# A change to a kernel

A Trainium2 kernel in Tile. Each change is traced through the code before it is run; then its result is given, and at the end why.

## The inputs

From the reference program:

~~~python
D_MODEL = 1024
BATCH = 1
SEQ = 256
DEPTH = 2
N_EVEN = (DEPTH + 1) // 2
N_ODD = DEPTH // 2
D_FF = 2816
RMS_EPS = 1e-6
MIX_WIDTH = D_MODEL
GMLP_WIDTH = MIX_WIDTH // 2
GMLP_GROUPS = 4
GMLP_GROUP_DIM = GMLP_WIDTH // GMLP_GROUPS
GMLP_CHUNK = 128
MOBA_WIDTH = MIX_WIDTH - GMLP_WIDTH
MOBA_HEAD_DIM = 128
MOBA_HEADS = MOBA_WIDTH // MOBA_HEAD_DIM
MOBA_BLOCK = 256
MOBA_TOPK = 3
MOBA_Q_CHUNK = 64
ROPE_THETA = 500000.0
ROT_DIM = MOBA_HEAD_DIM // 4
HYB_IN_WIDTH = 2 * GMLP_WIDTH + 3 * MOBA_WIDTH
CONV_WIDTH = 3
CONV_DIM = D_MODEL
NEG_INF = -1e30
kernel_name = 'hybrid_gmlp_moba_shortconv_macaron'
_drawn_inputs = setup_inputs
def setup_inputs(seed: int = 0) -> dict:
    key = jax.random.key(seed)
    ks = jax.random.split(key, 16)
    def nrm(k, shape, fan_in):
        return jax.random.normal(k, shape, jnp.float32) * (fan_in ** -0.5)
    def gain(k, shape):
        return 1.0 + 0.02 * jax.random.normal(k, shape, jnp.float32)
    return {
        'x': jax.random.normal(ks[0], (BATCH, SEQ, D_MODEL), jnp.float32),
        'positions': jnp.broadcast_to(jnp.arange(SEQ, dtype=jnp.int32)[None, :], (BATCH, SEQ)),
        'ffn_norm': gain(ks[1], (DEPTH, 2, D_MODEL)),
        'ffn_w_gate': nrm(ks[2], (DEPTH, 2, D_MODEL, D_FF), D_MODEL),
        'ffn_w_up': nrm(ks[3], (DEPTH, 2, D_MODEL, D_FF), D_MODEL),
        'ffn_w_down': nrm(ks[4], (DEPTH, 2, D_FF, D_MODEL), D_FF),
        'mix_norm': gain(ks[5], (DEPTH, D_MODEL)),
        'hyb_w_in': nrm(ks[6], (N_EVEN, D_MODEL, HYB_IN_WIDTH), D_MODEL),
        'gmlp_v_norm': gain(ks[7], (N_EVEN, GMLP_WIDTH)),
        'gmlp_w_s': nrm(ks[8], (N_EVEN, GMLP_GROUPS, GMLP_CHUNK, GMLP_CHUNK), GMLP_CHUNK),
        'gmlp_b_s': 1.0 + 0.1 * jax.random.normal(ks[9], (N_EVEN, GMLP_GROUPS, GMLP_CHUNK), jnp.float32),
        'hyb_w_out': nrm(ks[10], (N_EVEN, MIX_WIDTH, D_MODEL), MIX_WIDTH),
        'conv_w_in': nrm(ks[11], (N_ODD, D_MODEL, 3 * CONV_DIM), D_MODEL),
        'conv_w': nrm(ks[12], (N_ODD, CONV_WIDTH, CONV_DIM), CONV_WIDTH),
        'conv_w_out': nrm(ks[13], (N_ODD, CONV_DIM, D_MODEL), CONV_DIM),
        'final_norm': gain(ks[14], (D_MODEL,)),
    }
def setup_inputs(seed=0):
    import zlib
    import numpy as np
    out = dict(_drawn_inputs(seed))
    spreads = {}
    factors = {'ffn_norm': 2.903, 'gmlp_v_norm': 24.603, 'final_norm': 8.257, 'gmlp_b_s': 3.157}
    for name, (base, spread) in spreads.items():
        noise = np.random.default_rng([zlib.crc32(name.encode()), seed]).standard_normal(out[name].shape)
        drawn = base * np.exp(spread * noise) if base else spread * noise
        out[name] = jnp.asarray(drawn.astype(out[name].dtype))
    for name, factor in factors.items():
        out[name] = (out[name] * factor).astype(out[name].dtype)
    return out
~~~

## The kernel

This version passes the check below. Parts that the changes do not touch are left out, as marked.

~~~python
import math
from contextlib import ExitStack
import numpy as np
import concourse.bass as bass
import concourse.tile as tile
from concourse import mybir
from concourse._compat import with_exitstack
F32 = mybir.dt.float32
FR = mybir.dt.float32r
I32 = mybir.dt.int32
AF = mybir.ActivationFunctionType
ALU = mybir.AluOpType
AX = mybir.AxisListType
PSUM = bass.MemoryType.PSUM
P = 128
S = 256
NT = S // P
D = 1024
KB = D // P
FF = 2816
FB = FF // P
EPS = 1e-6
H = 4
HD = 128
HALF = 16
NEG = -1e30
RAW_BUFS = 5
HI_BUFS = 4
LO_BUFS = 4
AHEAD = 3
ORDER = "nnsnsnsnssnsnsnsnsnssnsssn"
class Item:
    def __init__(self, loads, split, sums=(), drop=None):
        self.loads, self.sums, self.split = loads, sums, split
        self.drop = [split] if drop is None else drop
class Weights:
    def __init__(self, nc, pool, items):
        self.nc, self.pool, self.items = nc, pool, items
        self.src = [load for item in items for load in item.loads]
        self.shapes = {name: tuple(src.shape) for name, src in self.src if src is not None}
        self.loaded = self.highs = self.lows = self.used = 0
        self.raw, self.parts, self.queue = {}, {}, []
        self.free = [f"raw{i}" for i in range(RAW_BUFS)]
    def load_piece(self, i, s, e):
        name, src = self.src[i]
        if name not in self.raw:
            tag = self.free.pop(0)
            shape = list(src.shape) if src is not None else [P, 4, 512]
            self.raw[name] = self.pool.tile(shape, F32, tag=tag, bufs=1, name="raw"), tag
            self.loaded = i + 1
        if src is not None:
            self.nc.sync.dma_start(self.raw[name][0][:, s:e], src[:, s:e])
    def load(self):
        while self.loaded < len(self.src) and self.free:
            src = self.src[self.loaded][1]
            self.load_piece(self.loaded, 0, 0 if src is None else src.shape[1])
    def tile(self, i):
        return self.raw[self.items[i].split][0]
    def part(self, i, tag):
        parts = self.parts.setdefault(i, {})
        if tag not in parts:
            parts[tag] = self.pool.tile(list(self.tile(i).shape), FR, tag=tag,
                                        bufs=HI_BUFS if tag == "whi" else LO_BUFS, name=f"{tag}{i}")
        return parts[tag]
    def sum(self, i):
        for dst, x, y, op in self.items[i].sums:
            self.nc.vector.tensor_tensor(self.raw[dst][0], self.raw[x][0], self.raw[y][0], op=op)
    def high(self, i, s, e):
        self.nc.scalar.activation(self.part(i, "whi")[:, s:e], self.tile(i)[:, s:e], AF.Copy)
        self.highs = i + 1
    def low(self, i, s, e):
        hi, lo, raw = self.part(i, "whi"), self.part(i, "wlo"), self.tile(i)
        self.nc.vector.tensor_tensor(lo[:, s:e], raw[:, s:e], hi[:, s:e].bitcast(F32), op=ALU.subtract)
        self.lows = i + 1
        if e == raw.shape[1]:
            for name in self.items[i].drop:
                self.free.append(self.raw.pop(name)[1])
            self.load()
    def afterwards(self, fn):
        self.queue.append(fn)
    def catch_up(self):
        n = min(len(self.items), self.used + AHEAD)
        while self.highs < n:
            self.sum(self.highs)
            self.high(self.highs, 0, self.tile(self.highs).shape[1])
        self.flush(min(len(self.items), self.used + AHEAD - 1))
    def flush(self, n=None):
        while self.lows < (self.highs if n is None else n):
            self.low(self.lows, 0, self.tile(self.lows).shape[1])
        queue, self.queue = self.queue, []
        for fn in queue:
            fn()
    def next(self, later=False):
        i = self.used
        self.used += 1
        if not later:
            self.catch_up()
        parts = self.parts.pop(i)
        return parts["whi"], parts["wlo"]
@with_exitstack
def block_kernel(ctx: ExitStack, tc: tile.TileContext, a, out):
    nc = tc.nc
    const = ctx.enter_context(tc.tile_pool(name="const", bufs=1))
    wpool = ctx.enter_context(tc.tile_pool(name="w", bufs=1))
    act = ctx.enter_context(tc.tile_pool(name="act", bufs=1))
    psum = ctx.enter_context(tc.tile_pool(name="psum", bufs=1, space=PSUM))
    ctx.enter_context(tc.manual_schedule())
    turns = {"ps": 0, "m": 0}
    def ps(i=None):
        if i is None:
            i = turns["ps"] = (turns["ps"] + 1) % 3
        return psum.tile([P, 2, 512], F32, tag=f"ps{i}", bufs=1, name="ps")
    def misc(i=None):
        if i is None:
            i = turns["m"] = (turns["m"] + 1) % 2
        return psum.tile([P, 512], F32, tag=f"m{i}", bufs=1, name="misc")
    def cols(w):
        return w.rearrange("(kb p) c -> p kb c", p=P)
    names = iter(range(1 << 20))
    def chunk(src):
        name = next(names)
        return Item([(name, src)], name)
    def plain_unit(g, u, c):
        for w in (g, u):
            for k in range(0, KB, 4):
                yield chunk(w[:, k:k + 4, c])
    def sum_unit(g, u, c):
        b11, b12, b21, b22, t = (next(names) for _ in range(5))
        lo, hi = slice(0, 4), slice(4, 8)
        yield Item([(b11, g[:, lo, c])], b11, drop=[])
        yield Item([(b12, u[:, lo, c]), (t, None)], t, [(t, b11, b12, ALU.subtract)])
        yield Item([(b22, u[:, hi, c])], b11, [(b12, b12, b22, ALU.add), (b11, b11, b12, ALU.subtract)], drop=[])
        yield Item([], b22)
        yield Item([], b12)
        yield Item([(b21, g[:, hi, c])], b21, drop=[])
        yield Item([], b11, [(b11, b11, b21, ALU.add)], drop=[b11, b21])
    def unit_cols(j):
        return slice(256 + j * 512, 256 + (j + 1) * 512)
    def ffn_items(l, s, natural):
# ... lines 140 to 142 left out
        plain = (i for j in (0, 2, 4) for i in plain_unit(g, u, unit_cols(j)))
        sums = (i for j in (1, 3) for i in sum_unit(g, u, unit_cols(j)))
        for c in ORDER:
            yield next(plain if c == "n" else sums)
        if natural:
            for c in range(2):
                for f in range(0, FB, 4):
                    yield chunk(d[:, f:min(f + 4, FB), c * 512:(c + 1) * 512])
        else:
            for dp in range(KB // 2):
                for f in range(0, FB, 8):
                    yield chunk(d[:, f:min(f + 8, FB), dp * 256:(dp + 1) * 256])
    def all_items():
        yield from ffn_items(0, 0, False)
        w = cols(a["hyb_w_in"][0])
        u = 0
        for c in (2, 3, 1, None, 4, None):
# ... lines 160 to 162 left out
            else:
                for k in range(0, KB, 4):
                    yield chunk(w[:, k:k + 4, c * 512:(c + 1) * 512])
        w = cols(a["hyb_w_out"][0])
# ... lines 167 to 178 left out
    W = Weights(nc, wpool, list(all_items()))
    ident = const.tile([P, P], F32, name="ident")
# ... lines 181 to 183 left out
    ones = const.tile([P, P], F32, name="ones")
    nc.vector.memset(ones, 1.0)
    causal = const.tile([P, NT * P], F32, name="causal")
# ... lines 187 to 189 left out
    warm = const.tile([P, 1], F32, name="warm")
    gains = {}
    def gain_rows(dma, sources):
        rows = act.tile([P, P], F32, tag="rows", bufs=2, name="rows")
# ... lines 194 to 198 left out
        def columns():
            m = misc(1)
            nc.tensor.transpose(m[:, :P], rows, ident)
            g = const.tile([P, r0], F32, name=f"gains_{sources[0][0]}")
            nc.vector.tensor_copy(g, m[:, :r0])
            c = 0
            for name, v in sources:
                gains[name] = g[:, c:c + v.shape[0]]
                c += v.shape[0]
        return columns
    def gain(name, i):
        return gains[name][:, i:i + 1]
    def mm_t(dst, w, x, start, stop):
        whi, wlo = w
        nc.tensor.matmul(dst, whi, x, start=start, stop=False, skip_group_check=True)
        nc.tensor.matmul(dst[:, :S], wlo, x[:, :S], start=False, stop=stop, skip_group_check=True)
    def mm_run(dst, ws, xs, start, stop):
        n = len(xs)
        for k in range(0, n, 2):
            for i in (k, k + 1):
                nc.tensor.matmul(dst, ws[i][0], xs[i], start=start and i == 0, stop=False, skip_group_check=True)
            for i in (k, k + 1):
                nc.tensor.matmul(dst[:, :S], ws[i][1], xs[i][:, :S], start=False, stop=stop and i == n - 1,
                                 skip_group_check=True)
    def mm_s(dst, w, x, start, stop):
        whi, wlo = w
        nc.tensor.matmul(dst[:, :S], whi, x[:, :S], start=start, stop=False, skip_group_check=True)
        nc.tensor.matmul(dst[:, :S], whi, x[:, S:], start=False, stop=False, skip_group_check=True)
        nc.tensor.matmul(dst[:, :S], wlo, x[:, :S], start=False, stop=stop, skip_group_check=True)
    def mm_n(dst, x, w, start, stop):
        (whi, wlo), (xhi, xlo) = w, x
        nc.tensor.matmul(dst, xhi, whi, start=start, stop=False, skip_group_check=True)
        nc.tensor.matmul(dst, xhi, wlo, start=False, stop=False, skip_group_check=True)
        nc.tensor.matmul(dst, xlo, whi, start=False, stop=stop, skip_group_check=True)
    def rsqrt(dst, src, scale, bias=EPS):
        n = src.shape[-1]
        def tmp(name, dtype=F32):
            return act.tile([P, n], dtype, tag=f"rs_{name}{n}", bufs=1, name=f"rs_{name}")
        v, h, q, z = tmp("v"), tmp("h", I32), tmp("q"), tmp("z")
        nc.vector.tensor_scalar(v, src, scale, bias, op0=ALU.mult, op1=ALU.add)
        nc.vector.tensor_scalar(h, v.bitcast(I32), 1, None, op0=ALU.logical_shift_right)
        nc.vector.tensor_scalar(h, h, -1.0, float(0x5F1FFFF9), op0=ALU.mult, op1=ALU.add)
        y = h.bitcast(F32)
        k = 0.375
        nc.vector.scalar_tensor_tensor(q, y, -0.703952253 * k, y, op0=ALU.mult, op1=ALU.mult)
        nc.vector.tensor_tensor(q, q, v, op=ALU.mult)
        nc.vector.scalar_tensor_tensor(z, q, 0.703952253 * 2.38924456 * k, y, op0=ALU.add, op1=ALU.mult)
        nc.vector.scalar_tensor_tensor(q, z, 1.0 / (k * k), z, op0=ALU.mult, op1=ALU.mult)
        nc.vector.tensor_tensor(q, q, v, op=ALU.mult)
        nc.vector.scalar_tensor_tensor(q, q, -10.0 / 3.0, q, op0=ALU.add, op1=ALU.mult)
        nc.vector.scalar_tensor_tensor(dst, q, 5.0, z, op0=ALU.add, op1=ALU.mult)
    def rsqrt_root(dst, src, scale, bias):
        v, q, y = (act.tile([P, 1], F32, tag=f"rr_{name}", bufs=1, name=f"rr_{name}") for name in "vqy")
        nc.scalar.activation(y, src, AF.Sqrt, scale=scale, bias=bias)
        nc.vector.tensor_scalar(v, src, scale, bias, op0=ALU.mult, op1=ALU.add)
        nc.vector.reciprocal(y, y)
        nc.vector.scalar_tensor_tensor(q, y, -0.5, y, op0=ALU.mult, op1=ALU.mult)
        nc.vector.tensor_tensor(q, q, v, op=ALU.mult)
        nc.vector.scalar_tensor_tensor(dst, q, 1.5, y, op0=ALU.add, op1=ALU.mult)
    def half(t, b):
        return t[:, b * S:(b + 1) * S]
    xT = [const.tile([P, 2 * S], F32, name=f"xT{c}") for c in range(KB // 2)]
    class Norm:
        def __init__(self, gain_of):
            self.gain_of = gain_of
            self.x = [None] * KB
            self.acc = act.tile([P, 2 * S], F32, tag="acc", bufs=1, name="acc")
            self.sums = self.rstd = self.rbc = None
        def parts(self, c, src):
            for b in range(2):
                d = 2 * c + b
                self.x[d] = act.tile([P, 2 * S], FR, tag=f"x{d}", name=f"x{d}")
                nc.scalar.activation(half(self.x[d], 0), half(src, b), AF.Copy, scale=self.gain_of(d))
            for b in range(2):
                d = 2 * c + b
                hi, lo = half(self.x[d], 0), half(self.x[d], 1)
                nc.vector.scalar_tensor_tensor(lo, half(src, b), self.gain_of(d), hi.bitcast(F32),
                                               op0=ALU.mult, op1=ALU.subtract)
        def squares(self, c):
            if c == 0:
                nc.scalar.activation(self.acc, xT[c], AF.Square)
            else:
                sq = act.tile([P, 2 * S], F32, tag="sq", bufs=1, name="sq")
                nc.scalar.activation(sq, xT[c], AF.Square)
                nc.vector.tensor_tensor(self.acc, self.acc, sq, op=ALU.add)
            if c == KB // 2 - 1:
                self.sums = act.tile([P, S], F32, tag="sums", bufs=1, name="sums")
                nc.vector.tensor_tensor(self.sums, half(self.acc, 0), half(self.acc, 1), op=ALU.add)
        def column(self):
            m = misc()
            for t in range(NT):
                nc.tensor.matmul(m[:, t:t + 1], self.sums[:, t * P:(t + 1) * P], ones[:, :1], start=True, stop=True)
            self.rstd = act.tile([P, NT], F32, tag="rstd", bufs=1, name="rstd")
            rsqrt(self.rstd, m[:, :NT], 1.0 / D)
        def broadcast(self):
            diag = act.tile([P, NT, P], F32, tag="diag", bufs=1, name="diag")
            for t in range(NT):
                nc.vector.tensor_scalar(diag[:, t], ident, self.rstd[:, t:t + 1], None, op0=ALU.mult)
            m = misc()
            nc.tensor.matmul(m[:, :S], ones, diag.rearrange("p t i -> p (t i)"), start=True, stop=True)
            self.rbc = act.tile([P, 1, S], F32, tag="rbc", bufs=1, name="rbc")
            nc.scalar.activation(self.rbc[:, 0], m[:, :S], AF.Copy)
            self.rbc2 = self.rbc.to_broadcast([P, 2, S])
    def residual(norm, y, scale):
        for c in y:
            for b in range(2):
                nc.vector.scalar_tensor_tensor(pair(xT[c]), y[c][:, :, b * S:(b + 1) * S], scale, pair(xT[c]),
                                               op0=ALU.mult, op1=ALU.add)
        for c in y:
            norm.parts(c, xT[c])
    def pair(t):
        return t.rearrange("p (b s) -> p b s", b=2)
    def big(name, dtype=F32):
        return act.tile([P, 2, 512], dtype, tag="h", bufs=11, name=name)
    def split(src, j, late=False):
        x = big(f"hx{j}", FR)
        hi, lo = x[:, :, :S], x[:, :, S:]
        nc.scalar.activation(hi, pair(src), AF.Copy)
        def low():
            nc.vector.tensor_tensor(lo, pair(src), hi.bitcast(F32), op=ALU.subtract)
        if late:
            W.afterwards(low)
        else:
            low()
        return [x[:, b] for b in range(2)]
    def copied(p, tag):
        r = act.tile([P, 2 * S], F32, tag=tag, bufs=2, name=tag)
        nc.scalar.activation(pair(r), p, AF.Copy)
        return r
    def added(p, tag):
        r = copied(p[:, :, S:], tag)
        nc.vector.tensor_tensor(pair(r), pair(r), p[:, :, :S], op=ALU.add)
        return r
    def by_token(x, row, tag):
        r = x if len(x.shape) == 2 else act.tile([P, 2 * S], F32, tag=tag, bufs=2, name=tag)
        nc.vector.tensor_tensor(pair(r), pair(x) if len(x.shape) == 2 else x, row.to_broadcast([P, 2, S]),
                                op=ALU.mult)
        return r
    def wcol(w, k, c):
        return w[0][:, k, c * P:(c + 1) * P], w[1][:, k, c * P:(c + 1) * P]
    def t_step(tiles, k, x, start, stop, mm=mm_t):
        for w, p in tiles:
            for b in range(2):
                mm(p[:, b], wcol(w, k, b), x, start, stop)
    def open_pairs(xs, order=range(KB), mm=mm_t):
        tiles = [(W.next(later=i > 0), ps()) for i in range(2)]
        W.flush(W.used + 1)
        order = list(order)
        for k in order:
            t_step(tiles, k, xs[k], k == order[0], k == order[-1], mm)
        return [p for _, p in tiles]
    def t_pair(xs, mid=None, mm=None):
        w, p = W.next(), ps()
        for b in range(2):
            if b and mid is not None:
                mid()
            if mm is None:
                mm_run(p[:, b], [wcol(w, k, b) for k in range(len(xs))], xs, True, True)
                continue
            for k in range(len(xs)):
                mm(p[:, b], wcol(w, k, b), xs[k], k == 0, k == len(xs) - 1)
        return p
    def out_projection(h, norm, order):
        ys = open_pairs(h, order)
        W.catch_up()
        residual(norm, dict(enumerate(ys)), 1.0)
        done = range(2)
        for c in range(2, KB // 2):
            y = t_pair(h)
            for d in done:
                norm.squares(d)
            residual(norm, {c: y}, 1.0)
            done = [c]
        norm.squares(c)
    class Sums:
        def __init__(self, norm):
            self.norm, self.parts = norm, []
        def gained(self):
            self.xg = [big(f"xg{k}").rearrange("p a (b s) -> p (a b) s", b=2) for k in range(2)]
            for d in range(KB):
                nc.scalar.activation(self.xg[d // 4][:, d % 4], half(xT[d // 2], d % 2), AF.Copy,
                                     scale=self.norm.gain_of(d))
            self.tmp = [big(f"xs{i}") for i in range(2)]
        def x(self, t, k):
            return self.xg[k][:, :, t * P:(t + 1) * P]
        def make(self, i):
            f = [self.tmp[j // 2][:, j % 2].rearrange("p (b i) -> p b i", b=4) for j in range(4)]
            if i == 0:
                nc.vector.tensor_tensor(f[0], self.x(1, 1), self.x(1, 0), op=ALU.subtract)
            elif i == 1:
                nc.vector.scalar_tensor_tensor(f[1], f[0], -1.0, self.x(0, 0), op0=ALU.mult, op1=ALU.subtract)
            elif i == 2:
                nc.vector.tensor_tensor(f[2], self.x(0, 1), f[1], op=ALU.add)
            else:
                nc.vector.tensor_tensor(f[3], self.x(1, 0), self.x(0, 0), op=ALU.subtract)
            r = big(f"xp{i}", FR)
            src = self.tmp[i // 2][:, i % 2]
            nc.scalar.activation(r[:, 0], src, AF.Copy)
            nc.vector.tensor_tensor(r[:, 1], src, r[:, 0].bitcast(F32), op=ALU.subtract)
            self.parts.append([[r[:, j, k * P:(k + 1) * P] for j in range(2)] for k in range(4)])
    room = {}
    def ffn(norm, nxt, hooks=None, opened=None):
        h = [None] * FB
        later = []
        def run_later():
            fn = later.pop(0) if later else None
            if fn is not None:
                fn()
        def gated(g, u):
            s, v = (by_token(x, norm.rbc, tag) for x, tag in ((g, "ev_g"), (u, "ev_u")))
            nc.scalar.activation(s, s, AF.Silu)
            nc.vector.tensor_tensor(v, s, v, op=ALU.mult)
            h[:2] = split(v, 0, True)
        def turned(v, f):
            def turn(q):
                m = misc(1)
                for b in range(2):
                    for t in range(NT):
                        o = (2 * q + b) * P
                        nc.tensor.transpose(m[:, b * S + t * P:b * S + (t + 1) * P], v[t][:, o:o + P], ident)
                h[f + 2 * q:f + 2 * q + 2] = split(m, f + 2 * q)
            later.extend([None, lambda: turn(0), None, lambda: turn(1)])
        def x_at(t, d):
            return tuple(half(norm.x[d], j)[:, t * P:(t + 1) * P] for j in range(2))
        def times(u, t, dst, src):
            nc.vector.scalar_tensor_tensor(dst, u, norm.rstd[:, t:t + 1], src, op0=ALU.mult, op1=ALU.mult)
        def silu(dst, g, t):
            nc.scalar.activation(dst, g, AF.Silu, scale=norm.rstd[:, t:t + 1])
        def plain(f):
            s = []
            for j in range(2):
                p = ps(1 + j)
                for i in range(2):
                    w = W.next()
                    for kk in range(4):
                        for t in range(NT):
                            mm_n(p[:, t], x_at(t, 4 * i + kk), (w[0][:, kk], w[1][:, kk]), i + kk == 0, i + kk == 4)
                    if i and j == 0:
                        for t in range(NT):
                            s.append(act.tile([P, 512], F32, tag="ev_g", bufs=2, name="s"))
                            silu(s[t], p[:, t], t)
                    if i and j == 1:
                        v = [act.tile([P, 512], F32, tag="ev_u", bufs=2, name="v") for t in range(NT)]
                        for t in range(NT):
                            times(p[:, t], t, v[t], s[t])
                        turned(v, f)
                    yield
        def summed(f):
            p, b = ps(0), misc(0)
            a, c = p[:, 0], p[:, 1]
            if "sums" not in room:
                room["sums"] = act.tile([P, 4, 512], F32, tag="xn", bufs=1, name="r")
            p1, q15, q16, s0 = (room["sums"][:, i] for i in range(4))
            def product(dst, x, first, last):
                w = W.next()
                for kk in range(4):
                    mm_n(dst, x(kk), (w[0][:, kk], w[1][:, kk]), first and kk == 0, last and kk == 3)
            def add(dst, x, y):
                nc.vector.tensor_tensor(dst, x, y, op=ALU.add)
            product(a, lambda k: x_at(0, k), True, True)
            nc.scalar.activation(p1, a, AF.Copy)
            yield
            product(c, lambda k: xs.parts[0][k], True, True)
            add(q15, p1, c)
            yield
            product(b, lambda k: xs.parts[1][k], True, True)
            add(q16, p1, b)
            yield
            product(c, lambda k: xs.parts[2][k], False, True)
            add(q16, q16, c)
            yield
            product(b, lambda k: xs.parts[3][k], False, True)
            add(q15, q15, b)
            yield
            product(a, lambda k: x_at(0, 4 + k), False, True)
            silu(s0, a, 0)
            times(q16, 0, q16, s0)
            yield
            product(b, lambda k: x_at(1, 4 + k), False, True)
            add(p1, p1, b)
            silu(p1, p1, 1)
            times(q15, 1, q15, p1)
            turned([q16, q15], f)
            yield
        ps_pairs = opened or open_pairs(norm.x)
        norm.column()
        g0, u0 = (added(p, tag) for p, tag in zip(ps_pairs, ("ev_g", "ev_u")))
        W.catch_up()
        xs = Sums(norm)
        steps = {"n": (i for j in (0, 2, 4) for i in plain(2 + 4 * j)),
                 "s": (i for j in (1, 3) for i in summed(2 + 4 * j))}
        def first():
            norm.broadcast()
            gated(g0, u0)
            xs.gained()
        head = {0: first, 1: lambda: xs.make(0), 3: lambda: xs.make(1), 5: lambda: xs.make(2), 6: lambda: xs.make(3)}
        for i, kind in enumerate(ORDER):
            next(steps[kind])
            run_later()
            if i in head:
                head[i]()
            if hooks and i in hooks:
                hooks[i]()
        later[:] = [fn for fn in later if fn is not None]
        if nxt is None:
            return h, run_later
        for c in range(KB // 2):
            y = ps()
            for f0 in range(0, FB, 8):
                w = W.next()
                for b in range(2):
                    run_later()
                    n = min(8, FB - f0)
                    mm_run(y[:, b], [wcol(w, i, b) for i in range(n)], h[f0:f0 + n], f0 == 0, f0 + n == FB)
            residual(nxt, {c: y}, 0.5)
# ... lines 514 to 516 left out
    def load_small():
        small["turn"] = gain_rows(nc.sync, [
            ("mix", a["mix_norm"].rearrange("l (b p) -> (l b) p", p=P)),
            ("vn", a["gmlp_v_norm"].rearrange("l (b p) -> (l b) p", p=P)),
            ("cw", a["conv_w"].rearrange("l i (b p) -> (l i b) p", p=P))])
        pos = small["pos"] = const.tile([P, NT], I32, name="pos_i")
        nc.sync.dma_start(pos, a["positions"][0].rearrange("(t p) -> p t", p=P))
        invf = small["invf"] = const.tile([P, HALF], F32, name="invf")
        nc.sync.dma_start(invf, bass.AP(tensor=a["inv_freq"].tensor, offset=a["inv_freq"].offset,
                                        ap=[[0, P], [1, HALF]]))
        w_s = small["w"] = act.tile([P, H, P], F32, tag="sq", bufs=1, name="w_s")
        nc.sync.dma_start(w_s, a["gmlp_w_s"][0].rearrange("g t s -> t g s"))
        b_bc = small["b"] = act.tile([P, H, P], F32, tag="z", bufs=2, name="b_bc")
        nc.sync.dma_start(b_bc, bass.AP(tensor=a["gmlp_b_s"].tensor, offset=a["gmlp_b_s"].offset,
                                        ap=[[0, P], [P, H], [1, P]]))
        nc.gpsimd.affine_select(out=w_s, in_=w_s, compare_op=ALU.is_ge, fill=0.0, base=0,
                                pattern=[[0, H], [-1, P]], channel_multiplier=1)
    def v3(x):
        return x.rearrange("p (t i) -> p t i", t=NT)
    def angles():
        n = NT * HALF
        def tmp(name):
            return const.tile([P, n], F32, name=name)
        posf = const.tile([P, NT, 1], F32, name="posf")
# ... lines 541 to 562 left out
    def sines():
        ang, ng = small["ang"]
        sn, cs = (const.tile([P, NT * HALF], F32, name=name) for name in ("sin1", "cos1"))
        nc.scalar.activation(sn, ang, AF.Sin)
        nc.scalar.activation(cs, ng, AF.Sin)
        small["sc"] = sn, cs
    def tables():
        sn, cs = small["sc"]
        cc = const.tile([P, NT, 1, 2, HALF], F32, name="cos2")
        ss = const.tile([P, NT, 1, 2, HALF], F32, name="sin2")
        for j in range(2):
            nc.vector.tensor_copy(cc[:, :, 0, j], v3(cs))
        nc.vector.tensor_scalar(ss[:, :, 0, 0], v3(sn), -1.0, None, op0=ALU.mult)
        nc.vector.tensor_copy(ss[:, :, 0, 1], v3(sn))
        small["rot"] = cc, ss
    def turn_small():
        small["turn"]()
        wp = misc(1)
        for g in range(H):
            nc.tensor.transpose(wp[:, g * P:(g + 1) * P], small["w"][:, g], ident)
        w_t = small["wt"] = act.tile([P, H, P], F32, tag="z", bufs=2, name="w_t")
        nc.scalar.activation(w_t.rearrange("p g t -> p (g t)"), wp, AF.Copy)
    turn = gain_rows(nc.scalar, [("ffn", a["ffn_norm"].rearrange("l s (b p) -> (l s b) p", p=P))])
    nc.scalar.activation(warm, ones[:, :1], AF.Silu)
    xin = act.tile([P, NT, D], F32, tag="xn", bufs=1, name="xin")
    x_src = a["x"][0].rearrange("(t p) d -> p t d", p=P)
    def load_x(c):
        nc.sync.dma_start(xin[:, :, c * S:(c + 1) * S], x_src[:, :, c * S:(c + 1) * S])
# ... lines 591 to 601 left out
    norm = Norm(lambda d: gain("ffn", d))
    turned = []
    def turn_x(c, p):
        for b in range(2):
            for t in range(NT):
                nc.tensor.transpose(p[:, b * S + t * P:b * S + (t + 1) * P],
                                    xin[:, t, (2 * c + b) * P:(2 * c + b + 1) * P], ident)
        turned.append(p)
    def prepare(c):
        s, e = 2 * c, 2 * c + 2
        W.high(0, s, e)
        W.low(0, s, e)
        norm.parts(c, turned[c])
        W.high(1, s, e)
        W.low(1, s, e)
# ... lines 617 to 619 left out
    opened = [(tuple(W.part(i, tag) for tag in ("whi", "wlo")), ps()) for i in range(2)]
# ... lines 621 to 629 left out
        W.next(later=True)
# ... lines 631 to 639 left out
    def start_hybrid():
        sines()
        turn_small()
    nxt = Norm(lambda d: gain("mix", d))
    ffn(norm, nxt, {8: load_small, 15: angles, 20: start_hybrid, 21: tables}, [p for _, p in opened])
    norm = nxt
    def project(mid=None):
        p = ps()
        for c in range(2):
            w = W.next()
            for kk in range(4):
                k = 4 * c + kk
                for t in range(NT):
                    mm_n(p[:, t], tuple(half(norm.x[k], j)[:, t * P:(t + 1) * P] for j in range(2)),
                         (w[0][:, kk], w[1][:, kk]), k == 0, k == KB - 1)
            if c == 0 and mid is not None:
                mid()
        return p
    def scaled(p, name, func=AF.Copy):
        r = big(name)
        for t in range(NT):
            nc.scalar.activation(r[:, t], p[:, t], func, scale=norm.rstd[:, t:t + 1])
        return [r[:, t] for t in range(NT)]
    def rotary(xs):
        cc, ss = small["rot"]
        for t, x in enumerate(xs):
            v = x.rearrange("p (h e) -> p h e", h=H)
            rot = v[:, :, :2 * HALF].rearrange("p h (j i) -> p h j i", j=2)
            ta = act.tile([P, H, 2, HALF], F32, tag="rot_a", bufs=2, name="rot_a")
            tb = act.tile([P, H, 2, HALF], F32, tag="rot_b", bufs=2, name="rot_b")
            nc.vector.tensor_tensor(ta, rot, cc[:, t].to_broadcast([P, H, 2, HALF]), op=ALU.mult)
            for j in range(2):
                nc.vector.tensor_tensor(tb[:, :, j], rot[:, :, 1 - j], ss[:, t, :, j].to_broadcast([P, H, HALF]),
                                        op=ALU.mult)
            nc.vector.tensor_tensor(rot, ta, tb, op=ALU.add)
    def heads_t(xs, name):
        r, p = big(name), ps()
        for t, x in enumerate(xs):
            for h in range(H):
                nc.tensor.transpose(p[:, t, h * P:(h + 1) * P], x[:, h * P:(h + 1) * P], ident)
        for t in range(NT):
            nc.scalar.activation(r[:, t], p[:, t], AF.Copy)
        return [r[:, t] for t in range(NT)]
# ... lines 683 to 685 left out
    def take_q():
        state["q"] = scaled(q_ps, "q")
        rotary(state["q"])
    k_ps = project(take_q)
    norm.broadcast()
    def take_k():
        state["k"] = scaled(k_ps, "k")
        rotary(state["k"])
        state["qt"] = heads_t(state["q"], "qT")
# ... lines 695 to 697 left out
    ssq = act.tile([P, NT], F32, tag="ssq", name="ssq")
    for t in range(NT):
        junk = act.tile([P, 512], F32, tag="ev_g", bufs=2, name="junk")
# ... lines 701 to 703 left out
    def scores():
        s0p, s1p = misc(), ps()
        pr0, pr1 = big("prob0"), big("prob1")
        for h in range(H):
            hs = slice(h * P, (h + 1) * P)
            nc.tensor.matmul(s0p[:, hs], q_t[0][:, hs], k_t[0][:, hs], start=True, stop=True)
        for h in range(H):
            hs = slice(h * P, (h + 1) * P)
            for t in range(NT):
                o = (h % 2) * S + t * P
                nc.tensor.matmul(s1p[:, h // 2, o:o + P], q_t[1][:, hs], k_t[t][:, hs], start=True, stop=True)
        for pr, sp, t, n in ((pr0[:, 0], s0p, 0, 4), (pr1[:, 0], s1p[:, 0], 1, 2), (pr1[:, 1], s1p[:, 1], 1, 2)):
            keys = (t + 1) * P
# ... lines 717 to 719 left out
            mx = act.tile([P, H], F32, tag="mx", bufs=3, name="mx")
            sm = act.tile([P, H], F32, tag="sm", bufs=3, name="sm")
# ... lines 722 to 727 left out
        r2 = act.tile([P, NT], F32, tag="vrstd", name="vrstd")
        rsqrt(r2, ssq, 1.0 / 512)
        for t in range(NT):
            nc.vector.tensor_scalar(vg[t], vg[t], r2[:, t:t + 1], None, op0=ALU.mult)
    def normalize():
        for t, n, pr, sm in groups:
            nc.vector.reciprocal(sm[:, :n], sm[:, :n])
            nc.vector.tensor_tensor(pr, pr, sm[:, :n, None].to_broadcast([P, n, (t + 1) * P]), op=ALU.mult)
    def gate(p):
        u = by_token(added(p, "ev_u"), norm.rbc, "ev_u")
        nc.scalar.activation(u, u, AF.Gelu_apprx_tanh)
        return u
    def gated(c, u):
        nc.vector.tensor_tensor(mixed[c], mixed[c], u, op=ALU.mult)
        return split(mixed[c], f"c{c}")
    u_ps = t_pair(norm.x, scores)
    u0 = gate(u_ps)
    normalize()
    v_ps = project()
    v_sb = scaled(v_ps, "v")
    pt_ab, pt_c = big("pt_ab"), big("pt_c")
    pt_a = [pt_ab[:, c].rearrange("p (h k) -> p h k", h=2) for c in range(2)]
    pt_b = pt_c[:, 0].rearrange("p (h k) -> p h k", h=H)
    p = misc()
    for h in range(H):
        nc.tensor.transpose(p[:, h * P:(h + 1) * P], groups[0][2][:, h], ident)
    for c in range(2):
        nc.vector.tensor_copy(pt_a[c][:, :, :P], p[:, c * S:(c + 1) * S].rearrange("p (h k) -> p h k", h=2))
    p = ps()
    for c in range(2):
        for kt in range(NT):
            for h in range(2):
                o = (2 * kt + h) * P
                nc.tensor.transpose(p[:, c, o:o + P], groups[1 + c][2][:, h, kt * P:(kt + 1) * P], ident)
    for c in range(2):
        nc.scalar.activation(pt_a[c][:, :, P:], p[:, c, :S].rearrange("p (h k) -> p h k", h=2), AF.Copy)
        nc.scalar.activation(pt_b[:, 2 * c:2 * c + 2], p[:, c, S:].rearrange("p (h k) -> p h k", h=2), AF.Copy)
    mixed = []
    def mix():
        ms, m_ps = big("mixed"), ps()
        for c in range(2):
            p = m_ps[:, c]
            for b in range(2):
                g = 2 * c + b
                for n in range(NT):
                    o = b * S + n * P
                    nc.tensor.matmul(p[:, o:o + P], vg[n][:, g * P:(g + 1) * P], small["wt"][:, g],
                                     start=True, stop=True)
        for c in range(2):
            p, m = m_ps[:, c], ms[:, c]
# ... lines 778 to 784 left out
    def attend():
        o_ps = [misc(), misc()]
        for c in range(2):
            p = o_ps[c]
            for b in range(2):
                h = 2 * c + b
                hs = slice(h * P, (h + 1) * P)
                nc.tensor.matmul(half(p, b), v_sb[0][:, hs], pt_a[c][:, b], start=True, stop=False)
                nc.tensor.matmul(p[:, b * S + P:(b + 1) * S], v_sb[1][:, hs], pt_b[:, h], start=False, stop=True)
        for c in range(2):
            heads.extend(split(o_ps[c], f"c{c + 2}"))
    u_ps = t_pair(norm.x, mix)
    cat = gated(0, u0)
    attend()
    cat += gated(1, gate(u_ps)) + heads
    nxt = Norm(lambda d: gain("ffn", KB + d))
    out_projection(cat, nxt, (0, 1, 4, 5, 6, 7, 2, 3))
    norm = nxt
    nxt = Norm(lambda d: gain("ffn", 2 * KB + d))
    ffn(norm, nxt)
    norm = nxt
    nxt = Norm(lambda d: gain("mix", KB + d))
    ffn(norm, nxt)
    norm = nxt
    conv = []
    def convolve(c, cp, xp, r2):
        z = act.tile([P, 2, S + 2], F32, tag="z", bufs=2, name="z")
        nc.vector.memset(z[:, :, 0:2], 0.0)
        y = by_token(cp, r2, "ev_g")
        nc.vector.tensor_tensor(z[:, :, 2:], xp, pair(y), op=ALU.mult)
        for b in range(2):
            d = 2 * c + b
            nc.scalar.activation(half(y, b), z[:, b, 2:], AF.Copy, scale=gain("cw", 2 * KB + d))
        for i in (1, 0):
            for b in range(2):
                d = 2 * c + b
                nc.vector.scalar_tensor_tensor(half(y, b), z[:, b, i:i + S], gain("cw", i * KB + d), half(y, b),
                                               op0=ALU.mult, op1=ALU.add)
        nc.vector.tensor_tensor(pair(y), pair(y), norm.rbc2, op=ALU.mult)
        return y
    def conv_pair():
        return t_pair(norm.x, mm=mm_s)[:, :, :S]
    first = []
    for p, tag in zip(open_pairs(norm.x, mm=mm_s), ("ev_g", "ev_u")):
        first.append(copied(p[:, :, :S], tag))
    norm.column()
    W.catch_up()
    cp, xp = first[0], pair(first[1])
    bp = pair(copied(conv_pair(), "ev_u"))
    W.flush()
    norm.broadcast()
    r2bc = act.tile([P, S], F32, tag=f"rs_v{S}", bufs=1, name="r2bc")[:, None, :]
    nc.vector.tensor_tensor(r2bc, norm.rbc, norm.rbc, op=ALU.mult)
    for c in range(KB // 2):
        if c == 0:
            cn = copied(conv_pair(), "ev_g")
            W.flush()
            y = convolve(c, cp, xp, r2bc)
        nc.vector.tensor_tensor(pair(y), bp, pair(y), op=ALU.mult)
        conv += split(y, f"v{c}")
        if c < KB // 2 - 1:
            cp, xp = cn if c == 0 else conv_pair(), conv_pair()
            y = convolve(c + 1, cp, xp, r2bc)
            bp = conv_pair()
    nxt = Norm(lambda d: gain("ffn", 3 * KB + d))
    out_projection(conv, nxt, range(KB))
    norm = nxt
    g_bc = [act.tile([P, 512], F32, tag="z", bufs=2, name=f"g_bc{c}") for c in range(2)]
    def load_final():
        for c in range(2):
            nc.sync.dma_start(g_bc[c], bass.AP(tensor=a["final_norm"].tensor,
                                               offset=a["final_norm"].offset + c * 512, ap=[[0, P], [1, 512]]))
    def back():
        for c in range(2):
            p2 = ps()
            for t in range(NT):
                p = p2[:, t]
                for j in range(4):
                    src = xT[2 * c + j // 2][:, (j % 2) * S + t * P:(j % 2) * S + (t + 1) * P]
                    nc.tensor.transpose(p[:, j * P:(j + 1) * P], src, ident)
            for t in range(NT):
                p = p2[:, t]
                nc.vector.tensor_copy(xn[:, t, c * 512:(c + 1) * 512], p)
    h, run_later = ffn(norm, None, {8: load_final})
    xn = act.tile([P, NT, D], F32, tag="xn", bufs=1, name="xn")
    back()
    def down(y, w, f0, fs, t, lo, hi):
        ts_ = slice(t * P, (t + 1) * P)
        for f in fs:
            mm_n(y, tuple(half(h[f], j)[:, ts_] for j in range(2)), (w[0][:, f - f0, lo:hi], w[1][:, f - f0, lo:hi]),
                 f == 0, f == FB - 1)
    def finish(y, t, lo, hi, part):
        o = xn[:, t, lo:hi]
        nc.vector.scalar_tensor_tensor(o, y, 0.5, o, op0=ALU.mult, op1=ALU.add)
        junk = act.tile([P, 512], F32, tag="ev_g", bufs=2, name="junk")
        nc.scalar.activation(junk[:, :hi - lo], o, AF.Square, accum_out=part)
    def gained(t, lo, hi):
        nc.vector.tensor_tensor(xn[:, t, lo:hi], xn[:, t, lo:hi], g_bc[lo // 512][:, lo % 512:(hi - 1) % 512 + 1], op=ALU.mult)
    sums = [act.tile([P, 4], F32, tag="ssq_f", bufs=2, name=f"ssq_f{t}") for t in range(NT)]
    base = [act.tile([P, 1], F32, tag="base", bufs=2, name=f"base{t}") for t in range(NT)]
    rf = [act.tile([P, 1], F32, tag="rfin", bufs=2, name=f"rfin{t}") for t in range(NT)]
    blocks = [range(f, min(f + 4, FB)) for f in range(0, FB, 4)]
    p0, p1 = ps(), ps()
    y0 = [p0[:, t] for t in range(NT)]
    for fs in blocks:
        w = W.next()
        for t in range(NT):
            run_later()
            down(y0[t], w, fs[0], fs, t, 0, 512)
    y1 = [[(p1[:, 0], 512, 1024)], [(misc(), 512, 768), (misc(), 768, 1024)]]
    for fs in blocks[:3]:
        w = W.next()
        if fs[0] == 0:
            for t in range(NT):
                finish(y0[t], t, 0, 512, sums[t][:, 0:1])
                nc.vector.tensor_scalar(base[t], sums[t][:, 0:1], 1.0 / D, EPS, op0=ALU.mult, op1=ALU.add)
                gained(t, 0, 512)
        for t in range(NT):
            for y, lo, hi in y1[t]:
                down(y[:, :hi - lo], w, fs[0], fs, t, lo - 512, hi - 512)
    last = [(fs, W.next()) for fs in blocks[3:]]
    for t in range(NT):
        for j, (y, lo, hi) in enumerate(y1[t]):
            y = y[:, :hi - lo]
            for fs, w in last:
                down(y, w, fs[0], fs, t, lo - 512, hi - 512)
            finish(y, t, lo, hi, sums[t][:, 1 + j:2 + j])
            if hi < D:
                nc.vector.scalar_tensor_tensor(base[t], sums[t][:, 1 + j:2 + j], 1.0 / D, base[t],
                                               op0=ALU.mult, op1=ALU.add)
                gained(t, lo, hi)
            else:
                rsqrt_root(rf[t], sums[t][:, 1 + j:2 + j], 1.0 / D, base[t])
                o = act.tile([P, 512], F32, tag=("sq", "acc")[t], bufs=1, name="out_a")
                nc.scalar.activation(o, xn[:, t, :512], AF.Copy, scale=rf[t])
                nc.sync.dma_start(out[0, t * P:(t + 1) * P, :512], o)
                o = act.tile([P, 512], F32, tag="ev_u", bufs=2, name="out_b")
# ... lines 922 to 926 left out
_INS = ["x", "positions", "ffn_norm", "ffn_w_gate", "ffn_w_up", "ffn_w_down", "mix_norm", "hyb_w_in", "gmlp_v_norm",
        "gmlp_w_s", "gmlp_b_s", "hyb_w_out", "conv_w_in", "conv_w", "conv_w_out", "final_norm"]
def kernel(**inputs):
# ... lines 930 to 933 left out
    def give(name, v):
        arrays[f"in_{name}"] = v
        args[name] = nc.dram_tensor(f"in_{name}", v.shape, mybir.dt.from_np(v.dtype), kind="ExternalInput").ap()
# ... lines 937 to 939 left out
    out = nc.dram_tensor("out", (1, S, D), F32, kind="ExternalOutput").ap()
# ... lines 941 to 945 left out
~~~

## The check

Each version is built for the chip and then run in the instruction-level simulator with its race detector on. The run must end, and the outputs must be finite and agree with the reference within bounds. A version can fail by a data race, a semaphore race, a deadlock, NaN or inf, wrong values, a read of memory that it has not written, or a refusal by the build. The simulator fills memory that was never written with NaN and refuses most reads of bytes that still belong to an earlier tile. Tile gives a tile its slot at its first write; tiles of one tag take their slots in the order in which the code first writes them, while other ready work may be reordered; a deadlock over slots is found when the kernel is built.

## Change 1, to the kernel above

~~~diff
--- before.py
+++ after.py
@@ -38,7 +38,7 @@
         self.nc, self.pool, self.items = nc, pool, items
         self.src = [load for item in items for load in item.loads]
         self.shapes = {name: tuple(src.shape) for name, src in self.src if src is not None}
-        self.loaded = self.highs = self.lows = self.used = 0
+        self.loaded = self.summed = self.highs = self.lows = self.used = 0
         self.raw, self.parts, self.queue = {}, {}, []
         self.free = [f"raw{i}" for i in range(RAW_BUFS)]
     def load_piece(self, i, s, e):
@@ -62,9 +62,11 @@
             parts[tag] = self.pool.tile(list(self.tile(i).shape), FR, tag=tag,
                                         bufs=HI_BUFS if tag == "whi" else LO_BUFS, name=f"{tag}{i}")
         return parts[tag]
-    def sum(self, i):
-        for dst, x, y, op in self.items[i].sums:
-            self.nc.vector.tensor_tensor(self.raw[dst][0], self.raw[x][0], self.raw[y][0], op=op)
+    def sums(self, n):
+        while self.summed < min(len(self.items), n):
+            for dst, x, y, op in self.items[self.summed].sums:
+                self.nc.vector.tensor_tensor(self.raw[dst][0], self.raw[x][0], self.raw[y][0], op=op)
+            self.summed += 1
     def high(self, i, s, e):
         self.nc.scalar.activation(self.part(i, "whi")[:, s:e], self.tile(i)[:, s:e], AF.Copy)
         self.highs = i + 1
@@ -81,9 +83,10 @@
     def catch_up(self):
         n = min(len(self.items), self.used + AHEAD)
         while self.highs < n:
-            self.sum(self.highs)
+            self.sums(self.highs + 1)
             self.high(self.highs, 0, self.tile(self.highs).shape[1])
         self.flush(min(len(self.items), self.used + AHEAD - 1))
+        self.sums(self.used + AHEAD + 1)
     def flush(self, n=None):
         while self.lows < (self.highs if n is None else n):
             self.low(self.lows, 0, self.tile(self.lows).shape[1])
@@ -121,8 +124,8 @@
         name = next(names)
         return Item([(name, src)], name)
     def plain_unit(g, u, c):
-        for w in (g, u):
-            for k in range(0, KB, 4):
+        for k in range(0, KB, 4):
+            for w in (g, u):
                 yield chunk(w[:, k:k + 4, c])
     def sum_unit(g, u, c):
         b11, b12, b21, b22, t = (next(names) for _ in range(5))
@@ -290,12 +293,12 @@
                 nc.tensor.matmul(m[:, t:t + 1], self.sums[:, t * P:(t + 1) * P], ones[:, :1], start=True, stop=True)
             self.rstd = act.tile([P, NT], F32, tag="rstd", bufs=1, name="rstd")
             rsqrt(self.rstd, m[:, :NT], 1.0 / D)
+            self.diag = act.tile([P, NT, P], F32, tag="diag", bufs=1, name="diag")
+            for t in range(NT):
+                nc.vector.tensor_scalar(self.diag[:, t], ident, self.rstd[:, t:t + 1], None, op0=ALU.mult)
         def broadcast(self):
-            diag = act.tile([P, NT, P], F32, tag="diag", bufs=1, name="diag")
-            for t in range(NT):
-                nc.vector.tensor_scalar(diag[:, t], ident, self.rstd[:, t:t + 1], None, op0=ALU.mult)
             m = misc()
-            nc.tensor.matmul(m[:, :S], ones, diag.rearrange("p t i -> p (t i)"), start=True, stop=True)
+            nc.tensor.matmul(m[:, :S], ones, self.diag.rearrange("p t i -> p (t i)"), start=True, stop=True)
             self.rbc = act.tile([P, 1, S], F32, tag="rbc", bufs=1, name="rbc")
             nc.scalar.activation(self.rbc[:, 0], m[:, :S], AF.Copy)
             self.rbc2 = self.rbc.to_broadcast([P, 2, S])
@@ -409,7 +412,7 @@
             nc.scalar.activation(s, s, AF.Silu)
             nc.vector.tensor_tensor(v, s, v, op=ALU.mult)
             h[:2] = split(v, 0, True)
-        def turned(v, f):
+        def turned(v, f, n):
             def turn(q):
                 m = misc(1)
                 for b in range(2):
@@ -417,7 +420,7 @@
                         o = (2 * q + b) * P
                         nc.tensor.transpose(m[:, b * S + t * P:b * S + (t + 1) * P], v[t][:, o:o + P], ident)
                 h[f + 2 * q:f + 2 * q + 2] = split(m, f + 2 * q)
-            later.extend([None, lambda: turn(0), None, lambda: turn(1)])
+            later.extend([None] * n + [lambda: turn(0)] + [None] * (2 - n) + [lambda: turn(1)])
         def x_at(t, d):
             return tuple(half(norm.x[d], j)[:, t * P:(t + 1) * P] for j in range(2))
         def times(u, t, dst, src):
@@ -425,23 +428,24 @@
         def silu(dst, g, t):
             nc.scalar.activation(dst, g, AF.Silu, scale=norm.rstd[:, t:t + 1])
         def plain(f):
-            s = []
-            for j in range(2):
-                p = ps(1 + j)
-                for i in range(2):
+            p, s = [None, None], []
+            for i in range(2):
+                for j in range(2):
                     w = W.next()
+                    if i == 0:
+                        p[j] = ps(1 + j)
                     for kk in range(4):
                         for t in range(NT):
-                            mm_n(p[:, t], x_at(t, 4 * i + kk), (w[0][:, kk], w[1][:, kk]), i + kk == 0, i + kk == 4)
+                            mm_n(p[j][:, t], x_at(t, 4 * i + kk), (w[0][:, kk], w[1][:, kk]), i + kk == 0, i + kk == 4)
                     if i and j == 0:
                         for t in range(NT):
                             s.append(act.tile([P, 512], F32, tag="ev_g", bufs=2, name="s"))
-                            silu(s[t], p[:, t], t)
+                            silu(s[t], p[0][:, t], t)
                     if i and j == 1:
                         v = [act.tile([P, 512], F32, tag="ev_u", bufs=2, name="v") for t in range(NT)]
                         for t in range(NT):
-                            times(p[:, t], t, v[t], s[t])
-                        turned(v, f)
+                            times(p[1][:, t], t, v[t], s[t])
+                        turned(v, f, 1)
                     yield
         def summed(f):
             p, b = ps(0), misc(0)
@@ -478,10 +482,9 @@
             add(p1, p1, b)
             silu(p1, p1, 1)
             times(q15, 1, q15, p1)
-            turned([q16, q15], f)
+            turned([q16, q15], f, 2)
             yield
         ps_pairs = opened or open_pairs(norm.x)
-        norm.column()
         g0, u0 = (added(p, tag) for p, tag in zip(ps_pairs, ("ev_g", "ev_u")))
         W.catch_up()
         xs = Sums(norm)
@@ -491,7 +494,8 @@
             norm.broadcast()
             gated(g0, u0)
             xs.gained()
-        head = {0: first, 1: lambda: xs.make(0), 3: lambda: xs.make(1), 5: lambda: xs.make(2), 6: lambda: xs.make(3)}
+        head = {0: norm.column, 1: first, 2: lambda: xs.make(0), 3: lambda: xs.make(1), 5: lambda: xs.make(2),
+                6: lambda: xs.make(3)}
         for i, kind in enumerate(ORDER):
             next(steps[kind])
             run_later()
@@ -734,13 +738,14 @@
             nc.vector.reciprocal(sm[:, :n], sm[:, :n])
             nc.vector.tensor_tensor(pr, pr, sm[:, :n, None].to_broadcast([P, n, (t + 1) * P]), op=ALU.mult)
     def gate(p):
-        u = by_token(added(p, "ev_u"), norm.rbc, "ev_u")
+        u = act.tile([P, 2 * S], F32, tag="ev_u", bufs=2, name="u")
+        nc.vector.tensor_tensor(pair(u), p[:, :, :S], norm.rbc2, op=ALU.mult)
         nc.scalar.activation(u, u, AF.Gelu_apprx_tanh)
         return u
     def gated(c, u):
         nc.vector.tensor_tensor(mixed[c], mixed[c], u, op=ALU.mult)
         return split(mixed[c], f"c{c}")
-    u_ps = t_pair(norm.x, scores)
+    u_ps = t_pair(norm.x, scores, mm_s)
     u0 = gate(u_ps)
     normalize()
     v_ps = project()
@@ -793,7 +798,7 @@
                 nc.tensor.matmul(p[:, b * S + P:(b + 1) * S], v_sb[1][:, hs], pt_b[:, h], start=False, stop=True)
         for c in range(2):
             heads.extend(split(o_ps[c], f"c{c + 2}"))
-    u_ps = t_pair(norm.x, mix)
+    u_ps = t_pair(norm.x, mix, mm_s)
     cat = gated(0, u0)
     attend()
     cat += gated(1, gate(u_ps)) + heads
@@ -827,17 +832,17 @@
     first = []
     for p, tag in zip(open_pairs(norm.x, mm=mm_s), ("ev_g", "ev_u")):
         first.append(copied(p[:, :, :S], tag))
-    norm.column()
     W.catch_up()
     cp, xp = first[0], pair(first[1])
     bp = pair(copied(conv_pair(), "ev_u"))
+    norm.column()
     W.flush()
+    cn = copied(conv_pair(), "ev_g")
     norm.broadcast()
     r2bc = act.tile([P, S], F32, tag=f"rs_v{S}", bufs=1, name="r2bc")[:, None, :]
     nc.vector.tensor_tensor(r2bc, norm.rbc, norm.rbc, op=ALU.mult)
     for c in range(KB // 2):
         if c == 0:
-            cn = copied(conv_pair(), "ev_g")
             W.flush()
             y = convolve(c, cp, xp, r2bc)
         nc.vector.tensor_tensor(pair(y), bp, pair(y), op=ALU.mult)
@@ -856,7 +861,7 @@
                                                offset=a["final_norm"].offset + c * 512, ap=[[0, P], [1, 512]]))
     def back():
         for c in range(2):
-            p2 = ps()
+            p2 = ps(1 + c)
             for t in range(NT):
                 p = p2[:, t]
                 for j in range(4):
@@ -867,7 +872,6 @@
                 nc.vector.tensor_copy(xn[:, t, c * 512:(c + 1) * 512], p)
     h, run_later = ffn(norm, None, {8: load_final})
     xn = act.tile([P, NT, D], F32, tag="xn", bufs=1, name="xn")
-    back()
     def down(y, w, f0, fs, t, lo, hi):
         ts_ = slice(t * P, (t + 1) * P)
         for f in fs:
@@ -884,13 +888,16 @@
     base = [act.tile([P, 1], F32, tag="base", bufs=2, name=f"base{t}") for t in range(NT)]
     rf = [act.tile([P, 1], F32, tag="rfin", bufs=2, name=f"rfin{t}") for t in range(NT)]
     blocks = [range(f, min(f + 4, FB)) for f in range(0, FB, 4)]
-    p0, p1 = ps(), ps()
+    p0 = ps(0)
     y0 = [p0[:, t] for t in range(NT)]
     for fs in blocks:
         w = W.next()
         for t in range(NT):
             run_later()
             down(y0[t], w, fs[0], fs, t, 0, 512)
+        if fs[0] == 8:
+            back()
+    p1 = ps(1)
     y1 = [[(p1[:, 0], 512, 1024)], [(misc(), 512, 768), (misc(), 768, 1024)]]
     for fs in blocks[:3]:
         w = W.next()
~~~

### Trace

1. Hunks in order.
 - `Weights`: counter `summed`; `sum(i)` becomes `sums(n)`; `catch_up` ends with `self.sums(self.used + AHEAD + 1)`. Tags raw0 to raw4.
 - `plain_unit`: chunk order becomes g, u, g, u.
 - `Norm`: `diag` is made in `column()` and kept as `self.diag`.
 - `turned`: takes `n`, which places the two turns.
 - `plain`: `ps(1)` and `ps(2)` are both open over four steps.
 - `ffn`: `norm.column` runs in `head[0]`, `first` in `head[1]`, `make(0)` in `head[2]`.
 - `gate`: reads `p[:, :, :S]` with `rbc2`; both `t_pair` calls take `mm_s`.
 - Convolution: `column` and `cn` move.
 - Tail: `back` uses `ps(1 + c)` after block 8; `p0 = ps(0)`, `p1 = ps(1)`.

2. Early sums: can item n's sums spoil a tile still to be split? With n = used + 3, highs are done below n and lows below n-1, so only item n-1 lacks its low part. In `sum_unit`, item 1 writes t while its predecessor splits b11, which it only reads. Item 2 writes b12 and b11; its predecessor splits t, and item 0's low is done. Item 6 writes b11; its predecessor splits b21, and item 2's low on b11 is done. Interleaved plain items share no raw tile. Values stay right.

3. Are the operands in `self.raw` that early? The next `catch_up` formerly began with the same lows done, so the same loads were out. By count: ffn items 0 and 1 are the opened pair (`open_pairs` takes two; the ffn_items lines are partly left out), and ORDER index i is item i+2. The first item with sums is 6 (s1). At used = 3, lows below 5 are done, so the five tags hold b11, item 5, b12, t, item 7: present. Item 8 (s2) at used = 5, lows below 7: t is freed, and b11, b12, item 7, b22, item 9 fit. Item 15 (s7): b21 belongs to item 13, whose high has already run. Drops still come only in `low`, after item 6's sums. The `sums(self.highs + 1)` before each high finds the work done or does it. An extra `W.flush()` occurs only in the convolution, where items have no sums.

4. `plain`: loops are i outer, j inner, so `W.next()` yields g k0, u k0, g k4, u k4, matching `plain_unit`. Start holds at i=0, kk=0; stop at i=1, kk=3. `p[j][:, t]` is 512 fp32, one 2 KiB bank, the limit the Trainium skill's PSUM page gives for one matmul output. Three `ps` tags of two banks plus m0 and m1 make 8 banks. `summed` uses `ps(0)` and `misc(0)`, disjoint from ps1 and ps2. The opened pair's PSUM is read by `added` before step 0, so neither tag is still waiting on a later reader.

5. ORDER: n at 0, 1, 3, 5, 7, 10, 12, 14, 16, 18, 21, 25; s at 2, 4, 6, 8, 9, 11, 13 and 15, 17, 19, 20, 22, 23, 24. `column` is emitted at index 0; rstd is first read by `silu` at index 3 and by `first` at 1. `xs.gained` runs at 1 before `make(0)` at 2. Parts 0 to 3 are made at 2, 3, 5, 6 and used at 4, 6, 8, 9. Do the `misc()` tiles of `column` and `broadcast` meet `summed`'s `misc(0)`? They are written and read at indices 0 and 1, while b is first written at index 6. `gated` at 1 uses ev_g and ev_u; s comes at 3 and v at 5, and the queued low of v runs at index 2's flush. No tag is overtaken.

6. `turned` with n=2 gives None, None, turn0, turn1; n=1 gives the former list. Unit 1 of `summed` ends at 13; its turns fall at 15 and 16. Does unit 2 overwrite q15 or q16 first? It writes p1 at 15, q15 at 17 and q16 at 19, so both turns come earlier. The plain unit ending at 14 turns at 18 and 20, before v is renewed at 25. After index 25 four turns remain. In the down loop they run at f0=0 b=0, 1 and f0=8 b=0, 1. The first gives h14 and h15, needed by `h[8:16]`; h16 to h21 are ready before f0=16. In the last ffn they run in blocks 0 and 1.

7. Tag "h", 11 slots: by index 20 it holds at most hx0, six turned tiles and four xp, which is 11; xg and xs are free after `make(3)`. xp's last use is at index 22, and the remaining four hx follow index 25. It fits.

8. `diag`: the tag existed already, and each `column` precedes its own `broadcast`. For the hybrid norm the `column` call is not in the printed lines, but `scaled` reads `norm.rstd` before `norm.broadcast()`, so one must precede. The next norm's `column` is after the previous `broadcast`.

9. `gate`: `mm_s` sums whi·hi, whi·lo and wlo·hi into `dst[:, :S]`, the same three products that `mm_t` spread over two halves and `added` joined. Does anything read the unwritten half? `gate` reads only `p[:, :, :S]`. The operands are one PSUM tensor and SBUF `rbc2`, a legal pair: the PSUM page allows a VectorE instruction one PSUM tensor input. Shapes are [P, 2, 256] on all sides. `rbc2` is set by the broadcast after `k_ps`. One ev_u tile per call, as with the in-place `by_token`.

10. Convolution: cp and cn take the two ev_g slots, xp and bp the two ev_u slots, all before `convolve` rewrites cp in place. `column` precedes `broadcast`, then r2bc reads rbc. W.next order (first two, bp, cn) is unchanged.

11. Tail: `back` runs after block 8, when all four turns have been emitted, so the "xn" slot's earlier tile, `room["sums"]`, has had its last reader. ps1 and ps2 were last read by the final plain unit's `silu` and `times`. `p0 = ps(0)` opens y0; ps0's last `summed` reader was emitted by index 24. `p1 = ps(1)` is written after `back`'s copy of ps1. `finish` reads xn only in the next loop, after both copies. The two `misc()` of y1 follow the turns' misc(1).

12. Weighing: no fault was found. The riskiest new access is the early sum into b11 and b12, closed by `self.flush(min(len(self.items), self.used + AHEAD - 1))` standing before it and by adjacent items never splitting a written tile. The next riskiest is the summed unit's delayed turn, closed by its end at index 16 before q15 is rewritten at 17. The forecast is a pass.

Verdict before the run: it passes the check (chance of passing: 93 in 100).

### Result

The version passed the check. It also gave the right result on a Trainium2 chip.

## Why change 1 passed

A near version deadlocked:

~~~text
DeadlockException: Deadlock detected!
Tile raw_7096 (needed by I-7097, InstDMACopy from kernel.py::52) is waiting for a slot of tag 'raw4' of pool 'w' (bufs=1); all of that tag's slots are held by raw_6888.
Tile ps_7081 (needed by I-7082, InstMatmult from kernel.py::869) is waiting for a slot of tag 'ps2' of pool 'psum' (bufs=1); all of that tag's slots are held by ps_6946.
Tile whi185_7122 (needed by I-7123, InstActivation from kernel.py::71) is waiting for a slot of tag 'whi' of pool 'w' (bufs=4); all of that tag's slots are held by whi181_6948, whi182_6994, whi183_7040, whi184_7092.
[cut]
~~~

From that version to this one:

~~~diff
--- before.py
+++ after.py
@@ -862,5 +862,5 @@
     def back():
         for c in range(2):
-            p2 = ps()
+            p2 = ps(1 + c)
             for t in range(NT):
                 p = p2[:, t]
@@ -889,5 +889,5 @@
     rf = [act.tile([P, 1], F32, tag="rfin", bufs=2, name=f"rfin{t}") for t in range(NT)]
     blocks = [range(f, min(f + 4, FB)) for f in range(0, FB, 4)]
-    p0, p1 = ps(), ps()
+    p0 = ps(0)
     y0 = [p0[:, t] for t in range(NT)]
     for fs in blocks:
@@ -898,4 +898,5 @@
         if fs[0] == 8:
             back()
+    p1 = ps(1)
     y1 = [[(p1[:, 0], 512, 1024)], [(misc(), 512, 768), (misc(), 768, 1024)]]
     for fs in blocks[:3]:
~~~

The easiest place to break is `back()`, now called inside the first down loop `if fs[0] == 8:`, while y0 is still accumulating. p0 keeps its slot until `finish(y0[t], ...)`, which comes only after all six blocks. The transposes in `back` therefore must not need p0's tag. `p0 = ps(0)` and `p2 = ps(1 + c)` give tags ps0, ps1 and ps2. `p1 = ps(1)` is written after `back` and waits only for its copy to xn.

The near version took all four of these tiles from `ps()`, which cycles over three tags. p0, p1 and the two tiles of `back` take four turns, so the second tile of `back` gets p0's tag. The message fits: a matmul (the class of the transpose in `back`) waits for 'ps2', held by ps_6946, likely p0. PE then cannot go on to the remaining blocks, whose end would let `finish` release p0. Hence whi181 to whi184 stay held, whi185 waits, and raw_7096 finds no raw slot; these look like consequences.

The deciding rule is in the code and the build message: with `bufs=1` and each engine's order fixed as written by `tc.manual_schedule()`, a tile cannot be freed when its last reader (here `finish` on VectorE) needs matmuls that stand behind the waiter on the waiter's own queue (here PE).

The early sums hold because catch_up flushes lows before `self.sums(self.used + AHEAD + 1)`, and because the one item whose low part is then still to come never splits a tile that those sums write.

The trace in hindsight. Step 11 decided it: it puts y0 in ps0 and `back` in ps1 and ps2, and p1 after the copy of ps1. It never said that p0 stays held across `back`, and step 12 ranked the sums and delayed turns as riskier.

Three slips. Step 3, "Item 15 (s7)": counted as in its own "Item 8 (s2)", it is s6. Step 5, "first read by `silu` at index 3 and by `first` at 1": `column` itself first reads rstd for diag, and `first` reads diag and rbc. Step 9, "that `mm_t` spread over two halves": the replaced `t_pair` calls passed no `mm` and so ran `mm_run`, which forms the same products.

Step 3 leans on partly left-out ffn_items, step 8 on an unprinted hybrid `column` call. The pass settles the doubts on slots and early sums; the chip run gave the right result.

To carry over. When a step is moved into a loop that holds an accumulating PSUM tile, list the tags open at that point and check that no round-robin tag of the moved step repeats one whose last reader needs work that comes later on the moved step's queue.
